# A change to a kernel

A Trainium2 kernel in raw Bass. Each change is traced through the code before it is run; then its result is given, and at the end why.

## The inputs

From the reference program:

~~~python
D_MODEL = 1024
BATCH = 1
SEQ = 1024
DEPTH = 1
CTX_LEN = 256
GRID_W = 64
N_MOD = 6
EPS = 1e-6
GLA_HEADS = 4
GLA_DK = 64
GLA_DV = 128
GLA_LR = 16
GLA_TAU = 16.0
GLA_CHUNK = 64
ML_HEADS = 4
ML_DH = 128
ML_CHUNK = 64
CONV_K = 3
N_GROUPS = 4
EXP_PER_GROUP = 8
N_EXPERTS = N_GROUPS * EXP_PER_GROUP
TOP_K = 2
D_EXPERT = 512
MOE_BLOCK = 128
GLA_QK_W = GLA_HEADS * GLA_DK
GLA_V_W = GLA_HEADS * GLA_DV
ML_W = ML_HEADS * ML_DH
MIX_W = GLA_V_W + ML_W
IN_SPLITS = (GLA_QK_W, GLA_QK_W, GLA_V_W, GLA_V_W, 2 * GLA_LR, 2 * ML_W, ML_W, ML_W, 2 * ML_HEADS, 2 * ML_HEADS)
IN_W = sum(IN_SPLITS)
MIX_WIDTH = 512
N_BRANCH = 4
MLA_HEADS = 8
QK_NOPE = 64
QK_ROPE = 32
V_HEAD = 64
Q_LORA = 384
KV_LORA = 256
ROPE_THETA = 10000.0
Q_BLOCK = 128
POOL_WINDOWS = (2, 4, 8, 16)
POOL_GROUP = MIX_WIDTH // 4
SSD_HEADS = 8
SSD_HEADDIM = 64
SSD_GROUPS = 2
SSD_STATE = 64
SSD_CHUNK = 128
CONV_WIDTH = 4
SSD_XBC = SSD_HEADS * SSD_HEADDIM + 2 * SSD_GROUPS * SSD_STATE
LRU_BLOCKS = 8
def setup_inputs(seed=0):
    out = dict(first_inputs(seed))
    for name, value in second_inputs(seed + 1).items():
        if name != "x":
            out[name + "_2"] = value
    return out
def setup_inputs(seed=0):
    import zlib
    import numpy as np
    out = dict(_drawn_inputs(seed))
    spreads = {}
    factors = {'ml_conv_b': 8.0,
     'ml_i_b': 8.0,
     'ml_norm_g': 3.014,
     'router_group_b': 3.49,
     'router_expert_b': 4.253,
     'q_norm_2': 8.0,
     'kv_norm_2': 8.0,
     'ssd_conv_b_2': 48.168,
     'ssd_d_2': 39.336,
     'lru_conv_b_2': 12.986,
     'lru_b_a_2': 200.0,
     'lru_b_i_2': 64.0,
     'g_ple_2': 200.0,
     'pool_scale_2': 5.961,
     'ssd_dt_bias_2': 64.0,
     'ssd_a_log_2': 8.0,
     'ssd_norm_2': 8.0,
     'lru_w_a_2': 2.925,
     'g_mlp_2': 3.628}
    for name, (base, spread) in spreads.items():
        noise = np.random.default_rng([zlib.crc32(name.encode()), seed]).standard_normal(out[name].shape)
        drawn = base * np.exp(spread * noise) if base else spread * noise
        out[name] = __import__('jax').numpy.asarray(drawn.astype(out[name].dtype))
    for name, factor in factors.items():
        out[name] = (out[name] * factor).astype(out[name].dtype)
    return out
~~~

## The kernel

This version passes the check below. Parts that the changes do not touch are left out, as marked.

~~~python
import math
from contextlib import ExitStack
import numpy as np
import concourse.bass as bass
from concourse import mybir
F32 = mybir.dt.float32
I32 = mybir.dt.int32
F32R = mybir.dt.float32r
U32 = mybir.dt.uint32
ALU = mybir.AluOpType
ACT = mybir.ActivationFunctionType
AX = mybir.AxisListType
P = 128
D = 1024
KD = D // P
SEQ, CTX = 1024, 256
TOT = CTX + SEQ
EPS = 1e-6
CH = 128
NCC, NCX = CTX // CH, SEQ // CH
NCH = NCC + NCX
GRID_W = 64
NEG = -1e30
BANK = 512
NE, NG, EG, DE = 32, 4, 8, 512
# ... lines 26 to 38 left out
    def sb(self, name, shape, dt=F32):
        return self.stack.enter_context(self.nc.sbuf_tensor(f"{self.name}_{name}", shape, dt, align_bytes=ALIGN if dt == F32R else 32))
    def ps(self, name, shape=(P, BANK)):
        return self.stack.enter_context(self.nc.psum_tensor(f"{self.name}_{name}", list(shape), F32))
    def sem(self, name):
        self.used.append(self.nc.alloc_semaphore(f"{self.name}_{name}"))
        return self.used[-1]
    def sems(self, name, n):
        return [self.sem(f"{name}{i}") for i in range(n)]
class Steps:
    def __init__(self, eng, sem, n=0):
        self.eng, self.sem, self.n = eng, sem, n
    def then(self, ins):
        ins.then_inc(self.sem, 1)
        self.n = self.n + 1
        self.eng.wait_ge(self.sem, self.n)
# ... lines 55 to 96 left out
ML_H, ML_D = 4, 128
ORDER = [list(range(NCH)), list(range(NCC - 1, -1, -1)) + list(range(NCH - 1, NCC - 1, -1))]
# ... lines 99 to 102 left out
class Head:
    NT, SLABS, RING = 2 * KD, 4, 3
    PIECES = [(0, BANK), (BANK, BANK), (2 * BANK, CTX)]
    def __init__(self, nc, s, q, A, C, hh, hl, banks):
        self.nc, self.A, self.C, self.h, self.mod = nc, A, C, (hh, hl), C["mod"]
        self.cs, self.bias = s.sb("cs", [P, KD, 2]), s.sb("bias", [P, 6 * KD])
        self.x = q.sb("x", [P, KD, TOT])
        self.w, self.rows = [q.sb(f"w{j}", [P, 4 * BANK]) for j in range(self.RING)], q.sb("rows", [2, self.NT * P])
# ... lines 111 to 113 left out
        self.pm, self.ps, self.slab = banks[0], banks[1:4], banks[4:8]
# ... lines 115 to 118 left out
        self.moved, self.turned = s.sem("h_moved"), s.sem("h_turned")
# ... lines 120 to 134 left out
        S = self.nc.scalar
# ... lines 136 to 157 left out
        mm_ = self.nc.tensor.matmul
# ... lines 159 to 171 left out
            mm = self.nc.tensor.transpose(self.pm[:, 2 * n:2 * n + 2], self.rows[:, n * P:(n + 1) * P], self.C["ident"][0:2, 0:2])
        mm.then_inc(self.turned, 1)
    def vector(self, dve):
        V, st = self.nc.vector, Steps(dve, self.own)
# ... lines 176 to 229 left out
class Inputs:
    def __init__(self, nc, s, A, R, hh, hl, banks):
        self.nc, self.A, self.R, self.h, self.banks = nc, A, R, (hh, hl), banks
# ... lines 233 to 237 left out
        self.filled, self.begun, self.taken, self.rounded, self.turned, self.placed = (
            s.sem("z_" + n) for n in ("filled", "begun", "taken", "rounded", "turned", "placed"))
        self.w_in, self.split, self.used, self.stored = s.sems("w_in", 2), s.sems("split", 2), s.sems("used", 2), s.sems("z_stored", 3)
# ... lines 241 to 245 left out
        self.rows = [i for i, p in enumerate(self.pieces) if Z_V <= p[0] < Z_MQK or Z_MV <= p[0] < Z_G]
# ... lines 247 to 270 left out
    def multiply(self, pe, count=1):
        for i in range(self.made, min(self.made + count, len(self.pieces))):
            n, a, m, last = self.pieces[i]
            j = n % 2
            pe.wait_ge(self.split[j], n // 2 + 1)
            earlier = [x for x in range(i) if self.bank[x] == self.bank[i]]
            if earlier:
                pe.wait_ge(self.taken, earlier[-1] + 1)
            if n == 0:
                self.head.ready(pe, i)
            out = self.banks[self.bank[i]][:, 0:m]
            for k in range(KD):
                part = slice(k * P, (k + 1) * P)
                mm = product3(self.nc, out, (self.high[j][:, part], self.low[j][:, part]), (self.h[0][:, k, a:a + m], self.h[1][:, k, a:a + m]), k == 0, k == KD - 1)
            mm.then_inc(self.used[j] if last else self.begun, 1)
            self.made += 1
    def rest(self, i):
        return self.A["ada_w"][Head.SLABS + i // 4][:, i % 4 * D:(i % 4 + 1) * D]
    def modulate(self, dve, count):
        for i in range(self.quarters, min(self.quarters + count, N_REST)):
            n, s = N_Z + i, i // 4
            dve.wait_ge(self.w_in[n % 2], 16 * (n // 2 + 1))
            if i % 4 == 0 and s >= 2:
                dve.wait_ge(self.reduced, s - 1)
            for x in range(2):
                k, w, acc = i % 4 * 2 + x, self.raw[n % 2][:, x * BANK:(x + 1) * BANK], self.acc[s % 2][:]
                dve.wait_ge(self.modulated, 2 * i + x)
                if k == 0:
                    self.nc.vector.tensor_scalar(acc, w, self.head.cs[:, k, 0:1], None, ALU.mult).then_inc(self.modulated, 1)
                else:
                    self.nc.vector.scalar_tensor_tensor(acc, w, self.head.cs[:, k, 0:1], acc, ALU.mult, ALU.add).then_inc(self.modulated, 1)
            self.quarters += 1
# ... lines 303 to 309 left out
    def bias(self, dve, out):
# ... lines 311 to 313 left out
    def arrived(self, eng, i):
        n, a, m, last = self.pieces[i]
# ... lines 316 to 319 left out
    def take(self, act, count, to=None):
        S = self.nc.scalar
        for i in range(self.moved, min(self.moved + count, len(self.pieces))):
            n, a, m, last = self.pieces[i]
            src = self.banks[self.bank[i]][:, 0:m]
            self.arrived(act, i)
            if i in self.slot:
                use = [x for x in self.slot if self.slot[x] == self.slot[i] and x < i]
                if use and max(use) in self.rows:
                    act.wait_ge(self.turned, self.rows.index(max(use)) + 1)
                if use and max(use) in self.out:
                    act.wait_ge(self.stored[self.slot[i]], 16 * sum(x in self.out for x in use))
                S.activation(self.ob[self.slot[i]][:, 0:m], src, ACT.Copy).then_inc(self.taken, 1)
            else:
                dst = to(n, a, m)
                for x, (d, lo, hi) in enumerate(dst):
                    ins = S.activation(d, src[:, lo:hi] if len(d.shape) == 2 else src[:, lo:hi].rearrange("p (r c) -> p r c", c=GRID_W), ACT.Copy)
                ins.then_inc(self.taken, 1)
            self.moved += 1
    def store(self, sp, n):
        for i, (tile, a, m, last) in enumerate(self.pieces):
            if tile == n:
                sp.wait_ge(self.taken, i + 1)
                sp.dma_start(self.R["z_g"][self.gate_of(n)][:, a - CTX:a - CTX + m], self.ob[self.slot[i]][:, 0:m]).then_inc(self.stored[self.slot[i]], 16)
    def turn(self, pe, bank, ident):
        x = self.turns
        i = self.rows[x]
        n, a, m, last = self.pieces[i]
# ... lines 348 to 350 left out
        for c in range(m // P):
            mm = self.nc.tensor.transpose(bank[:, c * P:(c + 1) * P], self.ob[self.slot[i]][:, c * P:(c + 1) * P], ident)
        mm.then_inc(self.turned, 1)
        self.turns += 1
    def place(self, act, bank, v):
        x = self.places
        n, a, m, last = self.pieces[self.rows[x]]
        head = n - Z_V if n < Z_MQK else n - Z_MV
        act.wait_ge(self.turned, x + 1)
        self.nc.scalar.activation(v[:, a // P:(a + m) // P, head, 0:P], bank[:, 0:m].rearrange("p (c t) -> p c t", t=P), ACT.Copy).then_inc(self.placed, 1)
        self.places += 1
class Embedding:
    UNITS = 2 * KD
    def __init__(self, nc, s, A, R, Z, hs, mem):
        self.nc, self.A, self.R, self.Z, self.mem, self.raw = nc, A, R, Z, mem, mem.emb_raw
        self.high, self.low = ([hs[:, x, k, 0:D] for k in range(4)] for x in range(2))
        self.arrived, self.rounded, self.split, self.made, self.taken = (s.sem("e_" + n) for n in ("arrived", "rounded", "split", "made", "taken"))
        self.stored = s.sems("e_stored", 3)
        self.multiplied = self.moved = 0
# ... lines 370 to 376 stand in the diff
                pool.wait_ge(self.split, i)
            pool.dma_start(raw if i < 2 else raw.rearrange("p (n c) -> p n c", n=4), part).then_inc(self.arrived, 16)
            if i == 0:
                self.Z.arrived(pool, len(self.Z.pieces) - 1)
            pool.wait_ge(self.arrived, 16 * (i + 1))
# ... lines 382 to 384 left out
    def multiply(self, pe, count):
        for m in range(self.multiplied, min(self.multiplied + count, self.UNITS)):
            n, c = divmod(m, 2)
            if m == 0:
                pe.wait_ge(self.split, 4)
                pe.wait_ge(self.Z.taken, len(self.Z.pieces))
            if m >= 2:
                pe.wait_ge(self.taken, m - 1)
            cut = slice(c * BANK, (c + 1) * BANK)
            for k in range(2):
                w = slice((n % 4 * 2 + k) * P, (n % 4 * 2 + k + 1) * P)
                x = 2 + n // 4
                mm = product3(self.nc, self.Z.banks[m % 2][:], (self.high[x][:, w], self.low[x][:, w]), (self.high[k][:, cut], self.low[k][:, cut]), k == 0, k == 1)
            mm.then_inc(self.made, 1)
            self.multiplied += 1
    def take(self, act, count):
        for m in range(self.moved, min(self.moved + count, self.UNITS)):
            n, c = divmod(m, 2)
            j = m % 3
            if m < 3:
                act.wait_ge(self.Z.stored[j], 16 * sum(self.Z.slot[i] == j for i in self.Z.out))
            else:
                act.wait_ge(self.stored[j], 16 * (m // 3))
            act.wait_ge(self.made, m + 1)
            self.nc.scalar.activation(self.Z.ob[j][:], self.Z.banks[m % 2][:], ACT.Copy).then_inc(self.taken, 1)
            act.wait_ge(self.taken, m + 1)
            act.dma_start(self.R["pw"][n][:, c * BANK:(c + 1) * BANK], self.Z.ob[j][:]).then_inc(self.stored[j], 16)
            self.moved += 1
# ... lines 413 to 415 left out
class GridConv:
    TILES, QUERIES, ROWS = 8, 4, SEQ // GRID_W
    def __init__(self, nc, s, q, A, R, w, b):
        self.nc, self.A, self.R, self.w, self.b = nc, A, R, w, b
# ... lines 420 to 422 left out
        self.consts, self.zeroed, self.summed, self.own, self.gated, self.stored = (
            s.sem("c_" + n) for n in ("consts", "zeroed", "summed", "own", "gated", "stored"))
        self.steps = 0
# ... lines 426 to 441 left out
        V, j, rows = self.nc.vector, n % 2, self.ROWS
        st = Steps(dve, self.own, self.steps)
# ... lines 444 to 458 left out
        self.steps = st.n
    def gate(self, act, n):
        act.wait_ge(self.summed, n + 1)
        cut = slice(0 if n >= self.QUERIES else CTX, TOT)
# ... lines 463 to 465 left out
class Linear:
# ... lines 467 to 471 left out
        self.nc, self.A, self.R, self.Z, self.pa, self.pk, self.pst, self.C = nc, A, R, Z, pa, pk, pst, C
# ... lines 473 to 479 left out
            self.state, self.mid, self.o = t.sb("state", [P, 4, GLA_DV]), t.sb("mid", [P, 4, GLA_DV]), t.sb("o", [P, 2, GLA_H, GLA_DV])
# ... lines 481 to 504 left out
        V, st = self.nc.vector, Steps(dve, self.own)
# ... lines 506 to 545 left out
        S, u = self.nc.scalar, self.u
# ... lines 547 to 551 left out
        S, g, u, f = self.nc.scalar, self.g, self.u, self.f
# ... lines 553 to 569 left out
    def span(self, n, d):
        return slice(ORDER[d][n] * CH, (ORDER[d][n] + 1) * CH)
    def step_tensor(self, pe, n, fills):
        mm_, pa, pk, pst = self.nc.tensor.matmul, self.pa, self.pk, self.pst
# ... lines 574 to 576 left out
        if i >= 0:
            if i:
                pe.wait_ge(self.o_taken, 2 * i)
            for d in range(2):
                for h in range(GLA_H):
                    r, at = slice(64 * (h % 2), 64 * (h % 2) + 64), (2 * d + h // 2) * CH
# ... lines 583 to 586 left out
            mm = self.nc.tensor.transpose(pk[:, q * CH:(q + 1) * CH], self.qk[q // 2][:, 2 + q % 2, self.span(n, q // 2)], self.C["ident"][:])
        mm.then_inc(self.kt_done, 1)
        self.Z.multiply(pe, fills[0])
        if i >= 0:
            pe.wait_ge(self.masked, i * 2 + 2)
            pe.wait_ge(self.mid_done, i + 1)
            for d in range(2):
                for h in range(GLA_H):
                    r, at = slice(64 * (h % 2), 64 * (h % 2) + 64), (2 * d + h // 2) * CH
# ... lines 596 to 605 left out
    def step_vector(self, dve, n, between):
        V = self.nc.vector
        st = Steps(dve, self.own, self.done + 3 * n)
# ... lines 609 to 627 left out
        V.tensor_tensor(self.state[:], self.state[:], self.mid[:], ALU.add).then_inc(self.stated, 1)
        dve.wait_ge(self.stated, n + 2)
    def kt_scalar(self, act, n):
        act.wait_ge(self.kt_done, n + 1)
        act.wait_ge(self.stepped, n)
        self.nc.scalar.activation(self.kt[:], self.pk[:].rearrange("p (q t) -> p q t", t=CH), ACT.Copy).then_inc(self.kt_taken, 1)
    def o_scalar(self, act, n):
# ... lines 635 to 637 left out
        act.wait_ge(self.o_done, i + 1)
        if i:
            act.wait_ge(self.o_stored, 32 * i)
        for x in range(2):
            self.nc.scalar.activation(self.o[:, :, x::2, :], self.pa[:, x].rearrange("p (d h e) -> p d h e", d=2, h=2), ACT.Copy).then_inc(self.o_taken, 1)
        act.wait_ge(self.o_taken, 2 * i + 2)
        for d in range(2):
            at = self.chunk(n, d) - NCC
            act.dma_start(self.R["og"][d, at * CH:(at + 1) * CH, :], self.o[:, d].rearrange("p h e -> p (h e)")).then_inc(self.o_stored, 16)
    def over(self, eng):
        eng.wait_ge(self.o_stored, 32 * NCX)
        eng.wait_ge(self.conv.stored, 16 * self.conv.TILES)
        eng.wait_ge(self.stated, NCH + 1)
class Memory:
    W = ML_D + 1
    def __init__(self, nc, s, q, A, R, Z, banks, C, earlier):
# ... lines 654 to 677 stand in the diff
        sp.wait_ge(self.zeroed, 2)
        for d in range(2):
            r = slice(32 * d, 32 * d + 4)
            sp.dma_start(self.ig[r, :], self.R["z_small"][4 * d:4 * d + 4, :]).then_inc(self.got, 16)
            sp.dma_start(self.fg[r, :], self.R["z_small"][32 + 4 * d:36 + 4 * d, :]).then_inc(self.got, 16)
        sp.dma_start(self.ib[:], self.A["ml_i_b"]).then_inc(self.got, 16)
        sp.dma_start(self.fb[:], self.A["ml_f_b"]).then_inc(self.got, 16)
    def gates_vector(self, dve):
        V, st = self.nc.vector, Steps(dve, self.own)
        ig, fg, t, unit = self.ig, self.fg, self.t, self.unit
        self.earlier.over(dve)
        V.memset(self.v[:, :, :, ML_D:], 1.0).then_inc(self.fourth, 1)
        V.memset(ig[:], 0.0).then_inc(self.zeroed, 1)
        V.memset(fg[:], 0.0).then_inc(self.zeroed, 1)
        st.then(V.memset(unit[:], 1.0))
        dve.wait_ge(self.got, 96)
        st.then(V.tensor_scalar(fg[:], fg[:], self.fb[:], None, ALU.add))
        st.then(V.scalar_tensor_tensor(t[:], fg[:], -1.0, fg[:], ALU.mult, ALU.min))
        dve.wait_ge(self.exped, 2)
        st.then(V.scalar_tensor_tensor(fg[:], fg[:], 0.0, t[:], ALU.min, ALU.subtract))
        seg = [[(slice(0, 4), slice(0, TOT), None)],
               [(slice(32, 36), slice(CTX - 1, None, -1), None), (slice(32, 36), slice(TOT - 1, CTX - 1, -1), 0)]]
        st.then(V.memset(t[:], 0.0))
        for d in range(2):
            for r, c, first in seg[d]:
                st.then(V.tensor_tensor_scan(out=t[r, c], data0=unit[r, c], data1=fg[r, c],
                                             initial=0.0 if first is None else t[r, 0:1], op0=ALU.mult, op1=ALU.add))
        st.then(V.tensor_scalar(ig[:], ig[:], self.ib[:], None, ALU.add))
        st.then(V.tensor_tensor(ig[:], ig[:], t[:], ALU.subtract))
        st.then(V.memset(fg[:], 0.0))
        for d in range(2):
            for r, c, first in seg[d]:
                st.then(V.tensor_tensor_scan(out=fg[r, c], data0=ig[r, c], data1=ig[r, c],
# ... lines 711 to 721 stand in the diff
        S.activation(self.t[:], self.t[:], ACT.Exp).then_inc(self.exped, 1)
# ... lines 723 to 733 stand in the diff
            n = min(8, 2 * NCH - 8 * b)
# ... lines 735 to 740 stand in the diff
    def late(self, n, d):
# ... lines 742 to 765 stand in the diff
            if n in REDUCED:
# ... lines 767 to 779 stand in the diff
                    pe.wait_ge(self.q_in[d], i + 1)
# ... lines 781 to 812 stand in the diff
            act.dma_start(self.R["om"][d, self.late(n, d), :], self.o[:, d].rearrange("p h e -> p (h e)")).then_inc(self.stored[d], 16)
    def vector(self, dve):
        V, H, W = self.nc.vector, ML_H, self.W
        heads = lambda x: x.rearrange("p (h t) -> p h t", h=H)
        three = lambda x: x[:, 0:3 * W].rearrange("p (h t) -> p h t", t=W)
# ... lines 818 to 862 stand in the diff
                dve.wait_ge(self.den_read, 3 * i + 3)
                st.then(V.scalar_tensor_tensor(self.den[:], self.den[:], -1.0, self.den[:], ALU.mult, ALU.max))
                for d in range(2):
                    st.then(V.tensor_tensor(self.den[:, d], self.den[:, d], self.cols[:, NCH + ORDER[d][n], d], ALU.max))
                st.then(V.reciprocal(self.den[:], self.den[:]))
                for d in range(2):
                    if i:
# ... lines 870 to 891 stand in the diff
        pa, pk, pst = s.ps("pa", [P, 2, BANK]), s.ps("pk"), s.ps("pst", [P, 2, BANK])
        blank = s.sb("blank", [P, P])
        Z = Inputs(nc, s, A, R, hs[:, 0], hs[:, 1], [s.ps(f"z{j}") for j in range(3)])
        constants = Linear.constants(s)
        with Stage(nc, "hd") as q:
# ... lines 897 to 899 left out
        with Stage(nc, "ml") as q:
            mem = Memory(nc, s, q, A, R, Z, [pa[:, 0], pa[:, 1], pst[:, 0], pst[:, 1], pk[:], Z.banks[2][:]], C, lin)
        mem.emb = emb = Embedding(nc, s, A, R, Z, hs, mem)
        turned = [pst[:, 0], pst[:, 1]]
        lin_v = lin.v[:].rearrange("p c (h e) -> p c h e", h=GLA_H)
        with nc.Block() as block:
            @block.sync
            def _(sp):
# ... lines 908 to 912 left out
                for n in range(N_Z):
# ... lines 914 to 916 left out
                    if n == 2:
                        sp.wait_ge(C["blanked"], 1)
                        sp.dma_start(R["yrows"][NE * SLOT:NBLK * SLOT, :].rearrange("(p b) (x n) -> p (b x) n", p=P, n=P),
                                     blank[:].unsqueeze(1).broadcast_to([P, KD * (NBLK - NE), P])).then_inc(C["cleared"], 16)
                        sp.dma_start(R["slots"].rearrange("(p b c) n -> p b (c n)", p=P, b=10),
                                     blank[:, 0:80].bitcast(I32).unsqueeze(1).broadcast_to([P, 10, 80])).then_inc(C["cleared"], 16)
# ... lines 923 to 1026 left out
class Bridge:
    H, NO, NW, NB, NT, NU = 8, 3, 3, 2, 3, 2 * KD
    def __init__(self, nc, A, R, C):
        self.nc, self.A, self.R, self.C, self.mod = nc, A, R, C, C["mod"]
# ... lines 1031 to 1039 left out
        self.rows_in = [m.sb(f"rows_in{j}", [P, D]) for j in range(2)]
# ... lines 1041 to 1081 left out
        A, R = self.A, self.R
# ... lines 1083 to 1183 left out
        T, C, mod = self.nc.tensor, self.C, self.mod
# ... lines 1185 to 1295 left out
        S = self.nc.scalar
# ... lines 1297 to 1423 left out
        V, mod, H = self.nc.vector, self.mod, self.H
        st = Steps(dve, self.own)
        heads = lambda x: x.rearrange("p (h e) -> p h e", h=H)
# ... lines 1427 to 1675 left out
        px, py, pg, pu, pt = s.ps("px", [P, 2 * BANK]), s.ps("py", [P, 2 * BANK]), s.ps("pg"), s.ps("pu"), s.ps("pt")
        carry = s.sb("carry", [P, 1])
        idx_in, scattered, stored = s.sem("idx_in"), s.sem("scattered"), s.sems("stored", 2)
        (carried, rounded, left, used, turned, xh_done, xl_done, silu, hid_done, h_turned, hh_done, hl_done, taken) = (s.sem(n) for n in (
            "carried", "rounded", "left", "used", "turned", "xh_done", "xl_done", "silu", "hid_done", "h_turned", "hh_done", "hl_done", "taken"))
# ... lines 1681 to 1732 left out
                        mm = nc.tensor.transpose(px[:, k * P:(k + 1) * P], x[j][:, k * P:(k + 1) * P], C["ident"][:])
# ... lines 1734 to 1744 left out
                        mm = nc.tensor.transpose(pt[:, k * P:(k + 1) * P], hid[:, k * P:(k + 1) * P], C["ident"][:])
# ... lines 1746 to 1888 left out
SH, SHD, SDN = 8, 64, 64
# ... lines 1890 to 1896 left out
        self.nc, self.A, self.R, self.C, self.h, self.gains = nc, A, R, C, (high, rest), gains
# ... lines 1898 to 1906 left out
        self.got, self.x_in = s.sems("j_got", self.NR), s.sems("j_x_in", 4)
# ... lines 1908 to 1917 left out
        cut = slice(q * 2 * P, (q + 1) * 2 * P)
# ... lines 1919 to 1924 left out
    def store(self, sp):
        for k in range(KD):
            sp.wait_ge(self.ended, k + 1)
            sp.dma_start(self.R["xa"][k], self.x[:, k, :]).then_inc(self.stored, 16)
        self.over(sp)
# ... lines 1930 to 1954 left out
        V, st = self.nc.vector, Steps(dve, self.own)
        at = lambda t: slice(t * P, (t + 1) * P)
# ... lines 1957 to 2026 left out
        S = self.nc.scalar
# ... lines 2028 to 2062 left out
        T, C = self.nc.tensor, self.C
# ... lines 2064 to 2110 left out
        self.nc, self.R, self.h, self.total, self.banks = nc, R, h, 2 * N_UG, banks
        self.W = Weights(nc, s, A["w_ug"], D, N_UG)
        self.ob = [s.sb(f"ob{j}", [P, SEQ]) for j in range(2)]
        self.begun, self.taken, self.stored = s.sem("begun"), s.sem("u_taken"), s.sems("u_stored", 2)
# ... lines 2115 to 2123 left out
        W, g, j = self.W, self.nc.gpsimd, n % 2
# ... lines 2125 to 2148 left out
    def multiply(self, pe, count=1):
        for m in range(self.made, min(self.made + count, self.total)):
            if m >= self.AHEAD:
                self.unit(pe, m)
            self.made += 1
# ... lines 2154 to 2159 left out
    def take(self, act, count=1):
        for m in range(self.moved, min(self.moved + count, self.total)):
            n, c = divmod(m, 2)
            if c:
                act.wait_ge(self.W.used[n % 2], n // 2 + 1)
            else:
                act.wait_ge(self.begun, n + 1)
                if n >= 2:
                    act.wait_ge(self.stored[n % 2], n // 2 * 16)
            self.nc.scalar.activation(self.ob[n % 2][:, c * BANK:(c + 1) * BANK], self.banks[m % len(self.banks)][:], ACT.Copy).then_inc(self.taken, 1)
            self.moved += 1
    def store(self, sp, n):
        sp.wait_ge(self.taken, 2 * n + 2)
        dst = self.R["u"][n] if n < N_U else self.R["gates"][n - N_U]
        sp.dma_start(dst, self.ob[n % 2][:]).then_inc(self.stored[n % 2], 16)
# ... lines 2175 to 2180 left out
        self.got, self.angled, self.own, self.done = s.sem("r_got"), s.sem("r_angled"), s.sem("r_own"), s.sem("r_done")
# ... lines 2182 to 2188 left out
        V, st, cosf, sinf = self.nc.vector, Steps(dve, self.own), self.cos, self.sin
# ... lines 2190 to 2213 left out
        self.nc, self.A, self.R, self.F, self.ps = nc, A, R, F, banks
# ... lines 2215 to 2220 left out
        (self.got, self.convd, self.summed, self.gated, self.ready, self.own, self.stored, self.done, self.act_own, self.gelued) = (
            s.sem("l_" + n) for n in ("got", "convd", "summed", "gated", "ready", "own", "stored", "done", "act_own", "gelued"))
# ... lines 2223 to 2237 left out
        V, st = self.nc.vector, Steps(dve, self.own)
# ... lines 2239 to 2281 left out
        S, a, t, sp8 = self.nc.scalar, self.a, self.t, self.sp8
# ... lines 2283 to 2308 left out
    def store(self, act, n):
        act.wait_ge(self.done, n + 1)
        act.dma_start(self.R["y"][12 + n], self.g[n][:]).then_inc(self.stored, 16)
# ... lines 2312 to 2315 left out
        self.nc, self.A, self.R, self.F, self.ps, self.buf = nc, A, R, F, banks, buf
# ... lines 2317 to 2601 left out
class Attention:
    QB = SEQ // P
    SCALE = (NOPE + ROPE) ** -0.5
# ... lines 2605 to 2771 left out
        def take(parts):
            nonlocal begun
            begun += parts
            F.take(act, made + begun // 2 - F.moved)
# ... lines 2776 to 3041 left out
class Tail:
    NB, NW, NHID, NPW = 6, 3, KD + 1, 8
# ... lines 3044 to 3163 left out
    def scalar(self, act):
# ... lines 3165 to 3173 left out
        for u, (kind, c, q, n) in enumerate(self.units):
            b, cut = self.banks[self.place[u] % self.NB], slice(c * BANK, (c + 1) * BANK)
# ... lines 3176 to 3206 left out
    def vector(self, dve):
# ... lines 3208 to 3222 left out
        def scale(j, k):
            at = self.x[:, k, j % 2 * BANK:(j % 2 + 1) * BANK]
# ... lines 3225 to 3236 left out
        def remainder(j, k):
            cut = slice(j % 2 * BANK, (j % 2 + 1) * BANK)
            dve.wait_ge(self.h_high, j * KD + k + 1)
            V.tensor_tensor(self.h[1][:, k, cut], self.y[k % 2][:], self.h[0][:, k, cut].bitcast(F32), ALU.subtract).then_inc(self.h_low, 1)
        for u, (kind, c, q, n) in enumerate(self.units):
            b, at, i = self.banks[self.place[u] % self.NB], self.x[:, n, c * BANK:(c + 1) * BANK], self.rank[u]
# ... lines 3243 to 3276 left out
def tail(nc, A, R, C, out, high, rest, gains):
    with Stage(nc, "t") as s:
        T = Tail(nc, s, A, R, C, out, high, rest, gains)
        with nc.Block() as block:
# ... lines 3281 to 3287 left out
            def _(pe):
                T.tensor(pe)
            @block.scalar
            def _(act):
                T.scalar(act)
# ... lines 3293 to 3299 stand in the diff
    R = {k: nc.dram_tensor(k, shape, F32, kind="Internal").ap() for k, shape in SCRATCH.items()}
    R["slots"] = nc.dram_tensor("slots", ((NBLK + 2) * SLOT, 16), I32, kind="Internal").ap()
    with Stage(nc, "all") as s:
        C = {k: s.sb(k, shape, dt) for k, shape, dt in (
            ("keep", [P, 2, P], I32), ("cut", [P, 2, P], F32), ("cutq", [P, P], F32), ("ident", [P, P], F32),
            ("earlier", [P, P], F32))}
        load(nc, "consts", [(t[:], A[k]) for k, t in C.items()])
        C["ones"], C["mod"], C["dest"], C["wt"] = s.sb("ones", [P, P]), s.sb("mod", [P, 6 * KD, 2]), s.sb("dest", [P, NCX, 2], I32), s.sb("wt", [P, NCX, 2])
        filled = s.sem("filled")
# ... lines 3309 to 3323 left out
def lay_out(I):
# ... lines 3325 to 3332 left out
    q, k, v, g, lr, mqk, mv, mo, mi, mf = np.split(w, np.cumsum([256, 256, 512, 512, 32, 1024, 512, 512, 8]), axis=1)
# ... lines 3334 to 3366 left out
def lay_out_second(I, A):
# ... lines 3368 to 3370 left out
    last = np.zeros((D, P), w.dtype)
# ... lines 3372 to 3425 left out
~~~

## The check

Each version is built for the chip and then run in the instruction-level simulator with its race detector on. The run must end, and the outputs must be finite and agree with the reference within bounds. A version can fail by a data race, a semaphore race, a deadlock, NaN or inf, wrong values, a read of memory that it has not written, or a refusal by the build. The simulator fills memory that was never written with NaN and refuses most reads of bytes that still belong to an earlier tile.

## Change 1, to the kernel above

~~~diff
--- before.py
+++ after.py
@@ -370,7 +370,7 @@
     def gpsimd(self, pool):
         A, g = self.A, self.nc.gpsimd
         parts = [A["pT"][:, 0, :], A["pT"][:, 1, :], *(A["w_ple"][4 * x:4 * x + 4, :, D:D + 2 * P].rearrange("n p c -> p n c") for x in range(2))]
-        pool.wait_ge(self.mem.start, 2)
+        pool.wait_ge(self.mem.start, 1)
         for i, part in enumerate(parts):
             raw = self.raw[:]
             if i:
@@ -654,24 +654,26 @@
         self.nc, self.A, self.R, self.Z, self.C, self.earlier = nc, A, R, Z, C, earlier
         self.X, self.Q, self.EQ, self.EX = banks[0:4:2], banks[1:4:2], banks[4], banks[5]
         self.banks = [banks[0], banks[1], banks[4]]
-        self.negm, self.cols = q.sb("negm", [64, TOT]), q.sb("cols", [P, 2 * NCH, 2, ML_H])
+        self.cols, self.mend, self.mbefore = q.sb("cols", [P, 2 * NCH, 2, ML_H]), q.sb("mend", [P, NCH, 2, ML_H]), q.sb("mbefore", [P, NCH, 2, ML_H])
+        self.kd = q.sb("kd", [P, 2, NCH, 2, ML_H])
         self.ib, self.fb = q.sb("ib", [64, 1]), q.sb("fb", [64, 1])
         self.v = q.sb("v", [P, NCH, ML_H, self.W])
         with Stage(nc, q.name + "a") as t:
-            self.ig, self.fg, self.t, self.unit = (t.sb(n, [64, TOT]) for n in ("ig", "fg", "t", "unit"))
+            self.ig, self.fg, self.t, self.unit, self.negm = (t.sb(n, [64, TOT]) for n in ("ig", "fg", "t", "unit", "negm"))
         with Stage(nc, q.name + "b") as t:
             self.q, self.k = t.sb("q", [P, ML_H, SEQ]), t.sb("k", [P, ML_H, TOT])
-            self.arg, self.inter, self.kw = ([t.sb(f"{n}{d}", [P, ML_H, CH]) for d in range(2)] for n in ("arg", "inter", "kw"))
+            self.arg, self.kw = ([t.sb(f"{n}{d}", [P, ML_H, CH]) for d in range(2)] for n in ("arg", "kw"))
+            self.inter = [[t.sb(f"inter{d}{x}", [P, ML_H, CH]) for x in range(2)] for d in range(2)]
             self.state, self.o = t.sb("state", [P, 2, ML_H, self.W]), t.sb("o", [P, 2, ML_H, CH])
-            self.den, self.kd = t.sb("den", [P, 2, ML_H]), t.sb("kd", [P, 2, 2, ML_H])
+            self.den = t.sb("den", [P, 2, ML_H])
             Z.acc = [t.sb(f"acc{j}", [P, BANK]) for j in range(2)]
             self.emb_raw = t.sb("emb_raw", [P, D])
-            self.mbefore = t.sb("mbefore", [P, 2, ML_H])
-        (self.zeroed, self.got, self.exped, self.rows, self.turned, self.own, self.read, self.in_, self.start, self.o_done, self.den_read, self.stepped, self.updated) = (
-            s.sem("m_" + n) for n in ("zeroed", "got", "exped", "rows", "turned", "own", "read", "in", "start", "o_done", "den_read", "stepped", "updated"))
-        self.decayed, self.fourth, self.given = s.sem("m_decayed"), s.sem("m_fourth"), s.sem("m_given")
-        self.rows_up, self.args, self.exps, self.qk_done, self.kt_done, self.q_in, self.weighed, self.kw_done, self.gave, self.arg_own, self.stored = (
-            s.sems("m_" + n, 2) for n in ("rows_up", "args", "exps", "qk_done", "kt_done", "q_in", "weighed", "kw_done", "gave", "arg_own", "stored"))
+        (self.zeroed, self.got, self.exped, self.rows, self.turned, self.own, self.read, self.k_in, self.queries_in, self.start, self.o_done, self.den_read, self.stepped, self.updated) = (
+            s.sem("m_" + n) for n in ("zeroed", "got", "exped", "rows", "turned", "own", "read", "k_in", "queries_in", "start", "o_done", "den_read", "stepped", "updated"))
+        self.decayed, self.fourth, self.given, self.sent, self.rates = (s.sem("m_" + n) for n in ("decayed", "fourth", "given", "sent", "rates"))
+        self.masked, self.inter_exped, self.arg_exped, self.qk_done, self.kt_done, self.q_in, self.weighed, self.kw_done, self.stored = (
+            s.sems("m_" + n, 2) for n in ("masked", "inter_exped", "arg_exped", "qk_done", "kt_done", "q_in", "weighed", "kw_done", "stored"))
+        self.rows_in = [s.sems(f"m_rows_in{d}", 2) for d in range(2)]
     def gates_load(self, sp):
         self.earlier.over(sp)
         sp.wait_ge(self.earlier.spilled, 16)
@@ -711,11 +713,21 @@
                                              initial=0.0 if first is None else fg[r, 0:1], op0=ALU.max, op1=ALU.max))
         st.then(V.tensor_scalar(self.negm[:], fg[:], -1.0, None, ALU.mult))
         V.tensor_tensor(t[:], self.negm[:], t[:], ALU.subtract).then_inc(self.rows, 1)
-        self.steps = st.n
         for b in range(3):
             dve.wait_ge(self.turned, b + 1)
             n = min(8, 2 * NCH - 8 * b)
             V.tensor_copy(self.cols[:, 8 * b:8 * b + n], self.banks[b][:, 0:n * 64].rearrange("p (c d r) -> p c d r", d=2, r=32)[:, :, :, 0:ML_H]).then_inc(self.read, 1)
+        mend, before, kd = self.mend, self.mbefore, self.kd
+        V.tensor_copy(mend[:], self.EQ[:, 256:256 + 2 * ML_H * NCH].rearrange("p (d h c) -> p c d h", d=2, h=ML_H)).then_inc(self.read, 1)
+        dve.wait_ge(self.read, 4)
+        st.then(V.memset(before[:], 0.0))
+        st.then(V.tensor_scalar(before[:, 1:, 0], mend[:, 0:NCH - 1, 0], -1.0, None, ALU.mult))
+        st.then(V.tensor_scalar(before[:, 0:NCC - 1, 1], mend[:, 1:NCC, 1], -1.0, None, ALU.mult))
+        st.then(V.tensor_scalar(before[:, NCC:NCH - 1, 1], mend[:, NCC + 1:, 1], -1.0, None, ALU.mult))
+        st.then(V.tensor_scalar(before[:, NCH - 1, 1], mend[:, 0, 1], -1.0, None, ALU.mult))
+        st.then(V.tensor_tensor(kd[:, 0], self.cols[:, 0:NCH], mend[:], ALU.add))
+        V.tensor_tensor(kd[:, 1], before[:], mend[:], ALU.add).then_inc(self.rates, 1)
+        self.steps = st.n
     def gates_scalar(self, act):
         S = self.nc.scalar
         act.wait_ge(self.own, 3)
@@ -723,11 +735,24 @@
         act.wait_ge(self.exped, 1)
         S.activation(self.t[:], self.t[:], ACT.Ln, bias=1.0).then_inc(self.exped, 1)
     def loads(self, act):
+        S = self.nc.scalar
+        act.wait_ge(self.rows, 1)
+        for d in range(2):
+            act.dma_start(self.R["negm"][d, 0], self.negm[32 * d:32 * d + ML_H, :]).then_inc(self.sent, 16)
         act.wait_ge(self.read, 3)
-        S = self.nc.scalar
         S.activation(self.cols[:, NCH:], self.cols[:, NCH:], ACT.Exp).then_inc(self.exped, 1)
-        act.dma_start(self.q[:], self.R["mqk"][0:4, :, CTX:TOT].rearrange("n p t -> p n t")).then_inc(self.in_, 16)
-        act.dma_start(self.k[:], self.R["mqk"][4:8].rearrange("n p t -> p n t")).then_inc(self.in_, 16)
+        act.wait_ge(self.rates, 1)
+        S.activation(self.kd[:], self.kd[:], ACT.Exp).then_inc(self.exped, 1)
+        act.wait_ge(self.exped, 4)
+        S.activation(self.kd[:, 0], self.kd[:, 0], ACT.Copy, scale=ML_D ** -0.5).then_inc(self.exped, 1)
+        act.wait_ge(self.sent, 32)
+        act.dma_start(self.k[:], self.R["mqk"][4:8].rearrange("n p t -> p n t")).then_inc(self.k_in, 16)
+        act.dma_start(self.q[:], self.R["mqk"][0:4, :, CTX:TOT].rearrange("n p t -> p n t")).then_inc(self.queries_in, 16)
+        for i in range(2):
+            self.load_rows(act, i)
+    def load_rows(self, act, i):
+        for d in range(2):
+            act.dma_start(self.inter[d][i % 2][:], self.R["negm"][d][:, :, self.span(NCC + i, d)].broadcast_to([P, ML_H, CH])).then_inc(self.rows_in[d][i % 2], 16)
     def gates_tensor(self, pe):
         pe.wait_ge(self.rows, 1)
         for b in range(3):
@@ -735,6 +760,12 @@
             for j in range(n):
                 a, c = (8 * b + j) // NCH, (8 * b + j) % NCH
                 mm = self.nc.tensor.transpose(self.banks[b][:, j * 64:(j + 1) * 64], (self.ig, self.t)[a][:, c * CH:(c + 1) * CH], self.C["ident"][0:64, 0:64])
+            if b == 2:
+                for d in range(2):
+                    for h in range(ML_H):
+                        at = 256 + (d * ML_H + h) * NCH
+                        mm = self.nc.tensor.matmul(self.EQ[:, at:at + NCH], self.C["ident"][0:64, 32 * d + h:32 * d + h + 1].broadcast_to([64, P]),
+                                                   self.negm[:, (CH - 1 if d == 0 else 0)::CH], start=True, stop=True)
             mm.then_inc(self.turned, 1)
     def span(self, n, d):
         return slice(ORDER[d][n] * CH, (ORDER[d][n] + 1) * CH)
@@ -742,24 +773,29 @@
         return slice((ORDER[d][n] - NCC) * CH, (ORDER[d][n] - NCC + 1) * CH)
     def four(self, bank, four, d):
         return [bank[:, h * self.W:(h + 1) * self.W] for h in range(3)] + [four[:, d * self.W:(d + 1) * self.W]]
+    def keys_tensor(self, pe, n):
+        for d in range(2):
+            if n:
+                pe.wait_ge(self.updated, 3 * (n - 1) + d + 1)
+            for h in range(ML_H):
+                mm = self.nc.tensor.transpose(self.X[d][:, h * CH:(h + 1) * CH], self.k[:, h, self.span(n, d)], self.C["ident"][:])
+            mm.then_inc(self.kt_done[d], 1)
     def tensor(self, pe, fills):
         mm_, Z, H = self.nc.tensor.matmul, self.Z, ML_H
-        pe.wait_ge(self.in_, 32)
-        pe.wait_ge(self.read, 3)
-        pe.wait_ge(self.start, 2)
+        pe.wait_ge(self.k_in, 16)
+        pe.wait_ge(self.read, 4)
+        pe.wait_ge(self.start, 1)
         pe.wait_ge(self.fourth, 1)
         pe.wait_ge(Z.taken, Z.first)
+        self.keys_tensor(pe, 0)
         for n in range(NCH):
             i = n - NCC
-            for d in range(2):
-                if n:
-                    pe.wait_ge(self.updated, 3 * (n - 1) + d + 1)
-                for h in range(H):
-                    mm = mm_(self.X[d][:, h * CH:(h + 1) * CH], self.C["ident"][0:64, 32 * d + h:32 * d + h + 1].broadcast_to([64, P]), self.negm[:, self.span(n, d)], start=True, stop=True)
-                mm.then_inc(self.rows_up[d], 1)
-                if i >= 0:
-                    if i:
-                        pe.wait_ge(self.given, 3 * i)
+            if i >= 0:
+                if i == 0:
+                    pe.wait_ge(self.queries_in, 16)
+                else:
+                    pe.wait_ge(self.given, 3 * i)
+                for d in range(2):
                     for h in range(H):
                         mm = mm_(self.Q[d][:, h * CH:(h + 1) * CH], self.k[:, h, self.span(n, d)], self.q[:, h, self.late(n, d)], start=True, stop=True)
                     mm.then_inc(self.qk_done[d], 1)
@@ -767,13 +803,6 @@
                 Z.reduce(pe, self.EQ, REDUCED[n])
             Z.multiply(pe, fills[n][0])
             self.emb.multiply(pe, EMBED_FILLS[n][0])
-            for d in range(2):
-                pe.wait_ge(self.args[d], n + 1)
-                for h in range(H):
-                    mm = self.nc.tensor.transpose(self.X[d][:, h * CH:(h + 1) * CH], self.k[:, h, self.span(n, d)], self.C["ident"][:])
-                mm.then_inc(self.kt_done[d], 1)
-            Z.multiply(pe, fills[n][1])
-            self.emb.multiply(pe, EMBED_FILLS[n][1])
             pe.wait_ge(self.updated, 3 * n)
             if i >= 0:
                 for d in range(2):
@@ -781,32 +810,54 @@
                     pe.wait_ge(self.weighed[d], i + 1)
                     for h, out in enumerate(self.four(self.Q[d], self.EQ, d)):
                         mm_(out, self.arg[d][:, h, :], self.v[:, ORDER[d][n], h, :], start=True, stop=False)
-                        mm = mm_(out, self.inter[d][:, h, :], self.state[:, d, h, :], start=False, stop=True)
+                        mm = mm_(out, self.inter[d][i % 2][:, h, :], self.state[:, d, h, :], start=False, stop=True)
                     mm.then_inc(self.o_done, 1)
             for d in range(2):
                 pe.wait_ge(self.kw_done[d], n + 1)
                 for h, out in enumerate(self.four(self.X[d], self.EX, d)):
                     mm = mm_(out, self.kw[d][:, h, :], self.v[:, ORDER[d][n], h, :], start=True, stop=True)
                 mm.then_inc(self.stepped, 1)
-            Z.multiply(pe, fills[n][2])
-            self.emb.multiply(pe, EMBED_FILLS[n][2])
+            Z.multiply(pe, fills[n][1])
+            self.emb.multiply(pe, EMBED_FILLS[n][1])
+            if n + 1 < NCH:
+                self.keys_tensor(pe, n + 1)
+    def keys_scalar(self, act, n):
+        for d in range(2):
+            act.wait_ge(self.kt_done[d], n + 1)
+            if n:
+                act.wait_ge(self.stepped, 2 * (n - 1) + d + 1)
+            for h in range(ML_H):
+                ins = self.nc.scalar.activation(self.kw[d][:, h, :], self.X[d][:, h * CH:(h + 1) * CH], ACT.Copy, scale=self.kd[:, 0, ORDER[d][n], d, h:h + 1])
+            ins.then_inc(self.kw_done[d], 1)
+    def decays_scalar(self, act, n):
+        S, i = self.nc.scalar, n - NCC
+        for d in range(2):
+            c, inter = ORDER[d][n], self.inter[d][i % 2]
+            act.wait_ge(self.masked[d], i + 1)
+            for h in range(ML_H):
+                ins = S.activation(inter[:, h, :], inter[:, h, :], ACT.Exp, bias=self.mbefore[:, c, d, h:h + 1])
+            ins.then_inc(self.inter_exped[d], 1)
+            for h in range(ML_H):
+                ins = S.activation(self.arg[d][:, h, :], self.arg[d][:, h, :], ACT.Exp, bias=self.cols[:, c, d, h:h + 1])
+            ins.then_inc(self.arg_exped[d], 1)
     def scalar(self, act, fills):
-        S, Z = self.nc.scalar, self.Z
+        Z = self.Z
+        self.keys_scalar(act, 0)
         for n in range(NCH):
             i = n - NCC
-            for d in range(2):
-                act.wait_ge(self.args[d], n + 1)
-                if i >= 0:
-                    S.activation(self.inter[d][:], self.inter[d][:], ACT.Exp).then_inc(self.exps[d], 1)
-                    S.activation(self.arg[d][:], self.arg[d][:], ACT.Exp).then_inc(self.exps[d], 1)
-                S.activation(self.kd[:, d], self.kd[:, d], ACT.Exp).then_inc(self.exps[d], 1)
-            Z.take(act, fills[n][0] + fills[n][1])
-            self.emb.take(act, EMBED_FILLS[n][0] + EMBED_FILLS[n][1])
-            if i > 0:
-                self.store(act, n - 1)
-            Z.take(act, fills[n][2])
-            self.emb.take(act, EMBED_FILLS[n][2])
-        self.store(act, NCH - 1)
+            Z.take(act, fills[n][0])
+            self.emb.take(act, EMBED_FILLS[n][0])
+            if NCC <= n + 1 < NCH:
+                self.decays_scalar(act, n + 1)
+            if i >= 0:
+                self.store(act, n)
+            if 0 <= i < NCX - 2:
+                act.wait_ge(self.o_done, 2 * i + 2)
+                self.load_rows(act, i + 2)
+            Z.take(act, fills[n][1])
+            self.emb.take(act, EMBED_FILLS[n][1])
+            if n + 1 < NCH:
+                self.keys_scalar(act, n + 1)
     def store(self, act, n):
         for d in range(2):
             act.wait_ge(self.given, 3 * (n - NCC + 1))
@@ -818,45 +869,34 @@
         both = lambda x: x[:, 0:2 * W].rearrange("p (d t) -> p d t", t=W)
         wide = lambda x, w=CH: x.unsqueeze(2).broadcast_to([P, x.shape[1], w])
         scale = ML_D ** -0.5
-        dve.wait_ge(self.exped, 3)
-        for x in (self.state, self.mbefore):
-            V.memset(x[:], 0.0).then_inc(self.start, 1)
-        dve.wait_ge(self.start, 2)
+        dve.wait_ge(self.sent, 32)
+        V.memset(self.state[:], 0.0).then_inc(self.start, 1)
+        dve.wait_ge(self.start, 1)
         st = Steps(dve, self.own, self.steps)
-        dve.wait_ge(self.in_, 32)
+        dve.wait_ge(self.exped, 5)
+        def mask(n):
+            i = n - NCC
+            for d in range(2):
+                dve.wait_ge(self.rows_in[d][i % 2], 16 * (i // 2 + 1))
+                V.tensor_tensor(self.arg[d][:], self.inter[d][i % 2][:], self.C["cut"][:, d].unsqueeze(1).broadcast_to([P, H, CH]), ALU.add).then_inc(self.masked[d], 1)
+        def weigh_queries(n):
+            i = n - NCC
+            if i == 0:
+                dve.wait_ge(self.queries_in, 16)
+            for d in range(2):
+                dve.wait_ge(self.inter_exped[d], i + 1)
+                inter = self.inter[d][i % 2]
+                V.tensor_tensor(inter[:], inter[:], self.q[:, :, self.late(n, d)], ALU.mult).then_inc(self.q_in[d], 1)
         for n in range(NCH):
             i = n - NCC
-            for d in range(2):
-                last = CH - 1 if d == 0 else 0
-                bcol = self.cols[:, ORDER[d][n], d]
-                dve.wait_ge(self.rows_up[d], n + 1)
-                pm = heads(self.X[d][:])
-                mend = pm[:, :, last]
-                st.then(V.tensor_tensor(self.kd[:, d, 0], bcol, mend, ALU.add))
-                st.then(V.tensor_tensor(self.kd[:, d, 1], self.mbefore[:, d], mend, ALU.add))
-                if i >= 0:
-                    st.then(V.tensor_tensor(self.inter[d][:], pm, wide(self.mbefore[:, d]), ALU.add))
-                    st.then(V.tensor_tensor(self.arg[d][:], pm, wide(bcol), ALU.add))
-                    st.then(V.tensor_tensor(self.arg[d][:], self.arg[d][:], self.C["cut"][:, d].unsqueeze(1).broadcast_to([P, H, CH]), ALU.min))
-                V.tensor_scalar(self.mbefore[:, d], mend, -1.0, None, ALU.mult).then_inc(self.args[d], 1)
-            self.Z.modulate(dve, MODULATION_FILLS[n][0])
-            for d in range(2):
-                e = n if i < 0 else i * 3 + NCC
-                if i >= 0:
-                    dve.wait_ge(self.exps[d], e + 1)
-                    V.tensor_tensor(self.inter[d][:], self.inter[d][:], self.q[:, :, self.late(n, d)], ALU.mult).then_inc(self.q_in[d], 1)
-                    dve.wait_ge(self.exps[d], e + 2)
+            if i >= 0:
+                for d in range(2):
+                    dve.wait_ge(self.arg_exped[d], i + 1)
                     dve.wait_ge(self.qk_done[d], i + 1)
                     V.scalar_tensor_tensor(self.arg[d][:], heads(self.Q[d][:]), scale, self.arg[d][:], ALU.mult, ALU.mult).then_inc(self.weighed[d], 1)
-                dve.wait_ge(self.exps[d], e + (1 if i < 0 else 3))
-                dve.wait_ge(self.kt_done[d], n + 1)
-                V.scalar_tensor_tensor(self.kw[d][:], heads(self.X[d][:]), scale, wide(self.kd[:, d, 0]), ALU.mult, ALU.mult).then_inc(self.kw_done[d], 1)
-            self.Z.modulate(dve, MODULATION_FILLS[n][1])
+            self.Z.modulate(dve, MODULATION_FILLS[n][0])
             if i >= 0:
                 dve.wait_ge(self.o_done, 2 * i + 2)
-            for d in range(2):
-                V.tensor_tensor(self.state[:, d], self.state[:, d], wide(self.kd[:, d, 1], W), ALU.mult).then_inc(self.decayed, 1)
-            if i >= 0:
                 for d in range(2):
                     V.tensor_copy(self.den[:, d, 0:3], three(self.Q[d])[:, :, ML_D]).then_inc(self.den_read, 1)
                 V.tensor_copy(self.den[:, :, 3], both(self.EQ)[:, :, ML_D]).then_inc(self.den_read, 1)
@@ -870,22 +910,28 @@
                         dve.wait_ge(self.stored[d], 16 * i)
                     V.tensor_tensor(self.o[:, d, 0:3], three(self.Q[d])[:, :, 0:ML_D], wide(self.den[:, d, 0:3]), ALU.mult).then_inc(self.given, 1)
                 V.tensor_tensor(self.o[:, :, 3], both(self.EQ)[:, :, 0:ML_D], wide(self.den[:, :, 3]), ALU.mult).then_inc(self.given, 1)
-            self.Z.modulate(dve, MODULATION_FILLS[n][2])
+            if NCC <= n + 1 < NCH:
+                mask(n + 1)
+            self.Z.modulate(dve, MODULATION_FILLS[n][1])
+            for d in range(2):
+                V.tensor_tensor(self.state[:, d], self.state[:, d], wide(self.kd[:, 1, ORDER[d][n], d], W), ALU.mult).then_inc(self.decayed, 1)
             dve.wait_ge(self.decayed, 2 * n + 2)
             for d in range(2):
                 dve.wait_ge(self.stepped, 2 * n + d + 1)
                 V.tensor_tensor(self.state[:, d, 0:3], self.state[:, d, 0:3], three(self.X[d]), ALU.add).then_inc(self.updated, 1)
             V.tensor_tensor(self.state[:, :, 3], self.state[:, :, 3], both(self.EX), ALU.add).then_inc(self.updated, 1)
             dve.wait_ge(self.updated, 3 * n + 3)
-            self.Z.modulate(dve, MODULATION_FILLS[n][3])
+            if NCC <= n + 1 < NCH:
+                weigh_queries(n + 1)
+            self.Z.modulate(dve, MODULATION_FILLS[n][2])
     def over(self, eng):
         for d in range(2):
             eng.wait_ge(self.stored[d], 16 * NCX)
 LINEAR_FILLS = [(1, 1)] * 4 + [(2, 1)] * 4 + [(1, 1)] * 2
-MEMORY_FILLS = [(1, 0, 1)] * 6 + [(0, 0, 0)] * 4
-REDUCED = {6: 1, 7: 2, 8: 2, 9: 1}
-EMBED_FILLS = [(0, 0, 0)] * 7 + [(2, 2, 2)] * 2 + [(2, 2, 0)]
-MODULATION_FILLS = [(0, 0, 0, 0)] * 5 + [(1, 2, 1, 2)] * 2 + [(2, 2, 2, 2)] + [(1, 2, 1, 2)] * 2
+MEMORY_FILLS = [(1, 1)] * 6 + [(0, 0)] * 4
+REDUCED = {6: 1, 7: 1, 8: 1, 9: 2}
+EMBED_FILLS = [(0, 0)] * 7 + [(3, 3)] * 2 + [(2, 2)]
+MODULATION_FILLS = [(0, 0, 0)] * 4 + [(0, 0, 1)] + [(1, 1, 2)] + [(2, 1, 2)] * 4
 def first_scans(nc, A, R, mod, C):
     with Stage(nc, "zs") as s:
         hs = s.sb("hs", [P, 2, KD, TOT], F32R)
@@ -3293,7 +3339,7 @@
             @block.vector
             def _(dve):
                 T.vector(dve)
-SCRATCH = dict(z_small=(64, TOT), z_g=(KD, P, SEQ), mqk=(8, P, TOT), og=(2, SEQ, 512), om=(2, SEQ, 512),
+SCRATCH = dict(z_small=(64, TOT), z_g=(KD, P, SEQ), mqk=(8, P, TOT), og=(2, SEQ, 512), om=(2, SEQ, 512), negm=(2, 1, ML_H, TOT),
                x1=(KD, P, SEQ), h2rows=(SEQ, D), yrows=(NBLK * SLOT, D),
                u=(N_U, P, SEQ), gates=(4 * KD, P, SEQ), y=(16, P, SEQ), xa=(KD, P, SEQ), xb=(KD, P, SEQ), pw=(KD, P, SEQ))
 def program(nc, A, out):
~~~

### Trace

1. The hunks, in order.
 - Embedding.gpsimd: the wait on `mem.start` drops from 2 to 1.
 - Memory.__init__: `negm` moves to sub-stage "a". `mend`, `mbefore` and `kd` go to q. `inter` gets two buffers per direction. Semaphores are renamed, and `rows_in` is 2x2.
 - gates_vector: a fourth `read` copy out of EQ, then `before` and `kd`, then `rates`.
 - loads: negm goes to DRAM, with exps of `cols` and `kd`, then the k and q loads and the first rows.
 - gates_tensor: eight tiny matmuls into EQ columns 256 and up.
 - tensor, scalar and vector loops: restructured, with new fill tables.
 - SCRATCH: `negm` (2,1,4,1280).

2. EQ layout. `banks[4]` is pk, both `self.banks[2]` and EQ. For b == 2, n = min(8, 20-16) = 4, so the transposes fill columns 0:256. The matmuls start at 256+(d*4+h)*10, ending at 336, within 512. Each one has start=True, which clears bits but not data, and each is a single-shot group. `negm[:, 127::128]` has 10 columns. Lhs is [64,128], rhs is [64,10], both from partition 0 with K=64. The one-hot `ident[0:64, 32d+h]` broadcast selects row 32d+h. `rows` >= 1 is met after the t write, and negm is written before it through `st.then`. The read splits as (d h c), which agrees with at.

3. Sub-stages "a" and "b" alias. Who still reads "a" when "b" is written? ig and t are read by PE until `turned` 3. negm is read by PE until `turned` 3 and by the two DMAs until `sent` 32. The k load waits for `sent` 32 and, earlier, `read` 3, which follows `turned` 3. The EQ matmuls are under that same third `turned` increment. fg and unit are last touched by DVE; its final touch of fg is closed through `st.then` before `rows`. The q load follows on the same queue. The row loads into `inter` follow too.

4. State memset. DVE waits for `sent` 32, and itself passed `turned` 3. acc and emb_raw are also in "b". Pool waits for `start` 1, whose increment follows `sent` 32. Z.acc is written by DVE in modulate, after that. Z.acc can also be read by PE in reduce; its order is through `reduced` and `modulated`.

5. The `before` values. `mbefore[c]` should be -negm-end of the previous chunk in order d. The old code set mbefore = -mend after each step, starting at 0. For d=0: before[c] = -mend[c-1], and before[0] = 0. For d=1 the order is 1,0,9,8,...,2. before[1] = 0; before[0] = -mend[1], which is slice 0:1 from mend[1:2]. before[2:9] = -mend[3:10], and before[9] = -mend[0]. The end column for d=1 is column 0 of the chunk; the scan runs backwards within it. All correct. kd[:,0] = cols + mend and kd[:,1] = before + mend match the old terms. The `read` >= 4 wait precedes the reads of mend. The last kd write needs kd[:,1] only, and `rates` increments on it. DVE kd[:,0] is waited by `st`. Is `cols[:,0:NCH]` ordered before kd[:,0]? `read` 4 covers it.

6. Activation in `loads`. The exp on cols[:, NCH:] starts after `read` 3. `exped` becomes 3. DVE concurrently reads cols[:, 0:NCH], which is disjoint. After `rates`, exp of kd takes it to 4. The wait on 4 orders the in-place scale, giving 5. All five are ACT increments on one semaphore. gates_scalar's waits are unchanged, with `exped` at 1 and 2 before. DVE waits for 5. The immediate Copy scale is legal. keys_scalar follows on ACT and reads `kd[:,0]` as a pointer scale. Does anything wait on `exped` 5 in ACT? The printed lines between are the wait for `sent` 32, the k load, the q load and four row loads, then keys_scalar(0), whose first wait is `kt_done[0]` >= 1. PE raises kt_done only after its waits on `k_in` 16, `read` 4, `start` 1, `fourth`, and `Z.taken` >= Z.first.

7. That leaves a question: does kt_done imply the fifth `exped` activation completed? `start` is incremented after `sent` 32, which depends only on `rows` and the DMAs. `k_in` 16 comes from a DMA that ACT issues after dispatching the Copy scaling; issue is not completion. So keys_scalar(0) reads kd[:,0] as a scale with no wait on `exped` 5 in the printed lines. The DVE wait for `exped` 5 comes after the `start` increment, so it does not feed kt_done. `Z.taken` >= Z.first depends on earlier ACT takes, and those precede or follow in lines left out. The Trainium skill says on the ScalarE side that an accumulator output used as the next op's scale operand reads stale, with one intervening op or a semaphore removing it, and that a same-engine read-after-write is to be treated as needing a semaphore. Here the writer is the Copy, the reader is the next ACT activation unless calls sit between `loads` and `scalar` in the lines left out. 

8. Is there a later ACT wait that transitively covers it? Between them ACT waits `act.wait_ge(self.sent, 32)`, which follows the DMAs sent before the Copy, so nothing. In `keys_scalar`, n = 0 has only the kt_done wait. For d = 1, kt_done[1] is the same chain. Nothing in the printed lines orders the write of `exped` 5 before this read. The kernel elsewhere writes such waits carefully: `act.wait_ge(self.exped, 4)` before the in-place Copy, and `act.wait_ge(self.taken, m + 1)` before a store.

9. The same test on decays_scalar. `masked[d]` is incremented by DVE after its `exped` 5 wait, so cols and mbefore reads are covered; mbefore by `rates`. The first inter read follows DVE's rows_in wait. The kw writes at n wait for `stepped` 2(n-1)+d+1, so PE is done. `inter` 0/1 reloads wait for `o_done` 2i+2, closing PE reads, and DVE's q_in is before that. The arg write by mask(n+1) follows DVE's own wait on o_done 2i+2. The DRAM negm reads follow `sent` 32. cut with ALU.add needs 0/-1e30 entries; under min it held large values for the kept side. `C["cut"]` comes from a host constant left out of the print.

10. Mask constants and counts. Old min took arg to cut, so the kept entries had to be at or above the largest argument. If those were 0, add works; a kept value such as +1e30 would break add. The constant's fill is not printed, so no finding rests on it. Modulation fills total 1+4+5*4 = 25 against old 12+8+12 = 32: old n=5,6 give 6 each, n=7 gives 8, n=8,9 give 6 each, total 32. New: n=4 gives 1, n=5 gives 4, n=6..9 give 5 each, total 25.

11. Correcting the importance of that count: N_REST is SLABS 4..5 times four quarters, and `ada_w` has six slabs per D or so; lines between may finish it, and REDUCED totals 5 against the old 6. The new REDUCED sums 1+1+1+2 = 5; the old one 1+2+2+1 = 6.
 `[(0, 0, 1)] + [(1, 1, 2)] + [(2, 1, 2)] * 4` sums to 1+4+20 = 25, and the old calls were capped by `min(..., N_REST)`. NT = 16 tiles of 128 is 2048 columns, SLABS = 4 of 512; 6*KD tiles is 6144 columns, so 12 slabs, 8 remaining, 32 quarters. The bias method and reduce bodies are left out and may handle the rest. Old reduced 6 of 8 with the remainder elsewhere, so 25 quarters finish slab 6 with one quarter of slab 7.

12. Does the drop leave a hang? Whether the seven missing quarters run after the loop lies in the omitted lines of first_scans, unchanged by this diff; the old remainder of 2 reductions had to happen there, while the quarters were complete at 32. `modulate` is capped and its tail call may be there. In the loop, reduce at n=9 reaches 5 slabs, needing 20 quarters; by the end of n=8 they total 15, and n=9 reduction comes before PE's products, with DVE reaching fills[0] at n=9 for 17 and needing `o_done` next.

13. Following that by hand depends on which DVE quarters `Z.reduce` awaits. Cumulative ends are n=4:1, 5:5, 6:10, 7:15, 8:20, 9:25. Step 12 miscounted: the end of n=8 is 20. Reduce totals are 1 by n=6 (needs 4, has 5), 2 by n=7 (needs 8, has 10), 3 by n=8 (needs 12, has 15), 5 by n=9 (needs 20, has 20). No cycle there. The match suggests slabs of four with a total beyond these left for later code.

14. Other PE/DVE order. PE keys at n+1 wait for `updated` 3n+d+1; four-way head 3 is in EX. ACT takes fills (1,1) before keys. EMBED sums 6+6+4 = 16 in both tables. MEMORY sums 12 in both. DVE's decay of state follows `o_done` at late n, and at early n the prior `updated` wait. `given` at 3i covers Q and EQ reads before PE overwrites.

15. Forecast: the slot arithmetic, aliasing and fill counts close, while the unordered access is `kd[:, 0]`, written by the Copy under `exped` 5 and read as `scale` by keys_scalar(0). It is certain in the printed lines on every schedule, before any value is compared, unless omitted ACT lines between the two calls carry a wait. The expected first report is a data race on SBUF.

Verdict before the run: it fails with a data race (chance of passing: 42 in 100).

### Result

The version deadlocked.

~~~text
DeadlockException: Deadlock detected!
simulate(): machine quiescent with 38 timeline(s) still parked — deadlock:
  The program has branches, so an instruction said to be still to come may never run.
  Core 0: PE is stuck at I-3559 (Matmult, kernel.py:307): zs_z_modulated (Sem118) is 50 and must be >= 56. Everything found on this core that adds to it has ru
~~~

## Trying a fix

PE waits at a Matmult, likely inside the left-out `reduce`, for `zs_z_modulated` 56 and finds 50; the message is cut after saying that every adder found has run. `modulate` adds two per quarter, and a slab has four quarters: 50 is 25 quarters, while 56 is seven slabs. The new `MODULATION_FILLS` sums to 1 + 4 + 4*5 = 25; the old one to 32. Step 10 counted this, but step 12 hoped for a later top-up. The remaining 8 slabs of `ada_w` need 32 quarters, so a repair must restore that sum. `REDUCED` slipped too, from 6 to 5; a left-out tail likely reduces the last two, so 6 belongs there whether its count is fixed or capped. The tables alone changed, so they are the place.

~~~diff
--- before.py
+++ after.py
@@ -930,7 +930,7 @@
 LINEAR_FILLS = [(1, 1)] * 4 + [(2, 1)] * 4 + [(1, 1)] * 2
 MEMORY_FILLS = [(1, 1)] * 6 + [(0, 0)] * 4
-REDUCED = {6: 1, 7: 1, 8: 1, 9: 2}
+REDUCED = {6: 1, 7: 2, 8: 2, 9: 1}
 EMBED_FILLS = [(0, 0)] * 7 + [(3, 3)] * 2 + [(2, 2)]
-MODULATION_FILLS = [(0, 0, 0)] * 4 + [(0, 0, 1)] + [(1, 1, 2)] + [(2, 1, 2)] * 4
+MODULATION_FILLS = [(0, 0, 0)] * 4 + [(0, 0, 1)] + [(1, 1, 2)] + [(2, 2, 3)] * 3 + [(2, 2, 2)]
 def first_scans(nc, A, R, mod, C):
     with Stage(nc, "zs") as s:
~~~

Quarters now end steps 5 to 9 at 5, 12, 19, 26 and 32. Reductions total 1, 3, 5 and 6 at steps 6 to 9 and need 4, 12, 20 and 24 quarters; 7, 14, 21 and 28 are reached before DVE waits for `o_done`. Slabs 2 to 7 find `reduced` at 1 to 6 in time, so no cycle forms. The risks are the unseen tail count, values never compared yet, and the `kd` read of step 7. Chance of passing: 85 in 100.

The patched version passed the check.

The pass shows that 32 quarters, together with the old `REDUCED` table, end the deadlock; it was not run on a chip. The patch cures the fault and adds no wait. It also takes back the new `REDUCED` table; no run tested that line alone, and it rests on a guess at a left-out tail. "The tables alone changed" is false: the change also cut the `modulate` calls in each step from four to three.

## Why change 1 failed

The rule that decides is that a wait for at least a count needs that many increments that can run before it, and the printed code supplies them only through `modulate`. Before the change its fills summed to the full 32 quarters, which protected the wait. A chip would hang too: the Trainium skill's page "Debugging Trainium Hangs" names unsatisfiable semaphore waits as a cause (not run).

The trace in hindsight. Step 12 is where it went wrong. Steps 10 and 11 had the facts: 25 against 32, and "8 remaining, 32 quarters". Step 12 then supposed that a "tail call may be there", and step 15 declared that the "fill counts close". The old table summed to exactly 32, so the kernel before the change needed no modulation after the loop, and the printed diff adds none. In `modulate`, `min(self.quarters + count, N_REST)` caps a total and cannot raise it. The gap of seven quarters was enough to forecast a hang.

Step 13 tested only the five reductions in the loop and left the rest "for later code". Step 11 also began with a smaller `N_REST`, "SLABS 4..5 times four quarters", which its own later count of 32 contradicts.

Step 9 says that `cut` "held large values for the kept side". The patched version adds that unchanged constant before an `Exp` and passed, so the kept entries cannot be large.

Steps 7 and 8 rested the forecast on the in-place Copy of `self.kd[:, 0]` and its use as `scale` in `keys_scalar`. The patched version keeps those lines, and its race detector reported nothing. The printed lines show no wait on `exped` 5 before `keys_scalar(act, 0)`, but `kt_done` follows PE's wait for `Z.taken` at `Z.first`, which covers the Copy when the last take it counts is issued after the Copy on ACT. Step 15 was wrong to expect that race as the first report.

To carry over. When a change rewrites tables that spread increments over a loop, sum each table against the full count that its consumer needs, and compare it with the old sum; a `min` cap does not make up a shortfall.
